# A change to a kernel

A Trainium2 kernel in Tile. Each change is traced through the code before it is run; then its result is given, and at the end why.

## The inputs

From the reference program:

~~~python
D_MODEL = 1024
BATCH = 1
SEQ = 1024
DEPTH = 1
N_META = 16
HEAD_DIM = 64
ATTN_HEADS = (D_MODEL // 2) // HEAD_DIM
KV_HEADS = 2
GQA_GROUP = ATTN_HEADS // KV_HEADS
ATTN_WIDTH = ATTN_HEADS * HEAD_DIM
KV_WIDTH = KV_HEADS * HEAD_DIM
LRU_WIDTH = D_MODEL // 2
LRU_BLOCKS = 8
LRU_BLOCK = LRU_WIDTH // LRU_BLOCKS
LRU_C = 8.0
CONV_WIDTH = 4
WINDOW = 128
BLOCK = 128
PAD = BLOCK - N_META
MIX_WIDTH = ATTN_WIDTH + LRU_WIDTH
IN_WIDTH = ATTN_WIDTH + 2 * KV_WIDTH + 2 * LRU_WIDTH
D_FF = 4 * D_MODEL
EPS = 1e-6
NEG = -1e30
kernel_name = "hymba_griffin_swa_sink_hybrid"
_drawn_inputs = setup_inputs
def setup_inputs(seed: int = 0) -> dict:
    key = jax.random.key(seed)
    ks = jax.random.split(key, 20)
    f32 = jnp.float32
    def nrm(k, shape, scale):
        return jax.random.normal(k, shape, f32) * scale
    u = jax.random.uniform(ks[10], (DEPTH, LRU_WIDTH), f32, 0.9, 0.999)
    a0 = u ** (1.0 / LRU_C)
    lru_lambda = jnp.log(a0) - jnp.log1p(-a0)
    return {
        "x": nrm(ks[0], (BATCH, SEQ, D_MODEL), 1.0),
        "meta_tokens": nrm(ks[1], (N_META, D_MODEL), 1.0),
        "g_pre_mix": 1.0 + nrm(ks[2], (DEPTH, D_MODEL), 0.05),
        "w_in": nrm(ks[3], (DEPTH, D_MODEL, IN_WIDTH), D_MODEL ** -0.5),
        "conv_w": nrm(ks[4], (DEPTH, CONV_WIDTH, LRU_WIDTH), CONV_WIDTH ** -0.5),
        "conv_b": nrm(ks[5], (DEPTH, LRU_WIDTH), 0.01),
        "w_a": nrm(ks[6], (DEPTH, LRU_BLOCKS, LRU_BLOCK, LRU_BLOCK), LRU_BLOCK ** -0.5),
        "b_a": nrm(ks[7], (DEPTH, LRU_WIDTH), 0.01),
        "w_x": nrm(ks[8], (DEPTH, LRU_BLOCKS, LRU_BLOCK, LRU_BLOCK), LRU_BLOCK ** -0.5),
        "b_x": nrm(ks[9], (DEPTH, LRU_WIDTH), 0.01),
        "lru_lambda": lru_lambda,
        "attn_sinks": nrm(ks[11], (DEPTH, ATTN_HEADS), 0.5),
        "w_out": nrm(ks[12], (DEPTH, MIX_WIDTH, D_MODEL), MIX_WIDTH ** -0.5),
        "g_post_mix": 1.0 + nrm(ks[13], (DEPTH, D_MODEL), 0.05),
        "g_pre_ffn": 1.0 + nrm(ks[14], (DEPTH, D_MODEL), 0.05),
        "w_ff1": nrm(ks[15], (DEPTH, D_MODEL, D_FF), D_MODEL ** -0.5),
        "w_ff2": nrm(ks[16], (DEPTH, D_FF, D_MODEL), D_FF ** -0.5),
        "g_post_ffn": 1.0 + nrm(ks[17], (DEPTH, D_MODEL), 0.05),
    }
def setup_inputs(seed=0):
    import zlib
    import numpy as np
    out = dict(_drawn_inputs(seed))
    spreads = {}
    factors = {'b_a': 33.567, 'b_x': 25.66, 'attn_sinks': 8.0}
    for name, (base, spread) in spreads.items():
        noise = np.random.default_rng([zlib.crc32(name.encode()), seed]).standard_normal(out[name].shape)
        drawn = base * np.exp(spread * noise) if base else spread * noise
        out[name] = __import__('jax').numpy.asarray(drawn.astype(out[name].dtype))
    for name, factor in factors.items():
        out[name] = (out[name] * factor).astype(out[name].dtype)
    return out
~~~

## The kernel

This version passes the check below.

~~~python
import math
from contextlib import ExitStack, contextmanager
import concourse.bass as bass
import concourse.tile as tile
from concourse import mybir
from concourse.masks import make_identity
from concourse._compat import with_exitstack
F32 = mybir.dt.float32
F32R = mybir.dt.float32r
AF = mybir.ActivationFunctionType
ALU = mybir.AluOpType
PSUM = bass.MemoryType.PSUM
DRAM = bass.MemoryType.DRAM
P = 128
D = 1024
KC = D // P
T = 1024
NMETA = 16
TT = T + NMETA
HD = 64
NPAIR = 4
NLRU = 4
DFF = 4096
NFF = DFF // P
EPS = 1e-6
NEG = -1e30
FILL_LAG = 1000
Q_COL, K_COL, V_COL, X_COL, Y_COL = 0, 512, 640, 768, 1280
@with_exitstack
def hybrid_layer(
    ctx: ExitStack,
    tc: tile.TileContext,
    x, meta_tokens, g_pre_mix, w_in, conv_w, conv_b, w_a, b_a, w_x, b_x,
    lru_lambda, attn_sinks, w_out, g_post_mix, g_pre_ffn, w_ff1, w_ff2,
    g_post_ffn, out,
):
    nc = tc.nc
    x, out = x[0], out[0]
    w_in, w_out, w_ff1, w_ff2 = w_in[0], w_out[0], w_ff1[0], w_ff2[0]
    const = ctx.enter_context(tc.tile_pool(name="const", bufs=1))
    small = ctx.enter_context(tc.tile_pool(name="small", bufs=4))
    slab = ctx.enter_context(tc.tile_pool(name="slab", bufs=1))
    ps = ctx.enter_context(tc.tile_pool(name="ps", bufs=2, space=PSUM))
    dpool = ctx.enter_context(tc.tile_pool(name="dpool", bufs=1, space=DRAM))
    bufs = {"raw": 2, "ws": 4, "a": 16, "b": 17, "c": 8, "d": 4, "e": 2}
    uid = [0]
    def slot(tag, shape, dt=F32):
        uid[0] += 1
        return slab.tile(shape, dt, tag=tag, name=f"{tag}{uid[0]}", bufs=bufs[tag])
    def pair(tag, shape):
        return slot(tag, shape, F32R), slot(tag, shape, F32R)
    def bank(tag, shape=(P, 512)):
        uid[0] += 1
        return ps.tile(list(shape), F32, tag=tag, name=f"ps_{tag}{uid[0]}")
    def f32(ap):
        return ap.bitcast(F32)
    @contextmanager
    def deferred(n):
        tc.cur_priority += n
        yield
        tc.cur_priority -= n
    last_lut = [None]
    def lut(*args, **kwargs):
        ins = nc.scalar.activation(*args, **kwargs).ins
        if last_lut[0] is not None:
            tc.add_manual_dep(
                ins, last_lut[0],
                mybir.DependencyInfo(
                    mybir.DependencyClass.NoSync, mybir.DependencyReason.DATA
                ),
                reason="lut",
            )
        last_lut[0] = ins.name
    def split(hi, lo, src, eng=None):
        if eng is None:
            nc.scalar.copy(hi, src)
        else:
            eng.tensor_copy(hi, src)
        nc.vector.tensor_tensor(lo, src, f32(hi), op=ALU.subtract)
    def split_scaled(hi, lo, src, scale):
        nc.scalar.activation(hi, src, AF.Copy, scale=scale)
        nc.vector.scalar_tensor_tensor(
            lo, src, scale, f32(hi), op0=ALU.mult, op1=ALU.subtract
        )
    def mm3(dst, lhs, rhs, start, stop):
        (lh, ll), (rh, rl) = lhs, rhs
        nc.tensor.matmul(dst, lh, rh, start=start, stop=False, skip_group_check=True)
        nc.tensor.matmul(dst, lh, rl, start=False, stop=False, skip_group_check=True)
        nc.tensor.matmul(dst, ll, rh, start=False, stop=stop, skip_group_check=True)
    ident = const.tile([P, P], F32, name="ident")
    make_identity(nc, ident)
    meta_t = slot("d", [NMETA, D])
    nc.sync.dma_start(meta_t, meta_tokens)
    xt = []
    def load_x(i):
        t_ = slot("c", [P, D])
        nc.sync.dma_start(t_, x[i * P : (i + 1) * P, :])
        xt.append(t_)
    load_x(0)
    load_x(1)
    g_r = slot("e", [16, P])
    nc.sync.dma_start(g_r[0:8, :], g_pre_mix.rearrange("o (k p) -> (o k) p", p=P))
    nc.sync.dma_start(g_r[8:16, :], g_pre_ffn.rearrange("o (k p) -> (o k) p", p=P))
    gcol = const.tile([P, 16], F32, name="gcol")
    pg = bank("o")
    nc.tensor.transpose(pg[:, :16], g_r, ident[:16, :16])
    nc.vector.tensor_copy(gcol, pg[:, :16])
    g_mix_col, g_ffn_col = gcol[:, 0:8], gcol[:, 8:16]
    half_pow = const.tile([P, 1], F32, name="half_pow")
    nc.gpsimd.memset(half_pow, -0.5)
    def rstd_of(ssq_parts, n=P):
        ms = small.tile([P, 1], F32, name="ms", tag="ms")
        if len(ssq_parts) == 1:
            nc.gpsimd.tensor_scalar(ms[:n], ssq_parts[0], EPS, None, op0=ALU.add)
        else:
            nc.vector.scalar_tensor_tensor(
                ms[:n], ssq_parts[0], EPS, ssq_parts[1], op0=ALU.add, op1=ALU.add
            )
        rs = small.tile([P, 1], F32, name="rs", tag="rs")
        nc.gpsimd.tensor_tensor(rs[:n], ms[:n], half_pow[:n], op=ALU.pow)
        return rs[:n]
    def load_cols(cols, tag="ws"):
        raw = slot("raw", [P, KC, P])
        o = 0
        for c0, n in cols:
            w, lo = c0
            nc.sync.dma_start(
                raw[:, :, o : o + n],
                w[:, lo : lo + n].rearrange("(k p) c -> p k c", p=P),
            )
            o += n
        hi, lo_ = pair(tag, [P, KC, P])
        split(hi, lo_, raw)
        return hi, lo_
    def w_q(j):
        return load_cols(
            [((w_in, Q_COL + HD * j), HD), ((w_in, Q_COL + HD * (j + 4)), HD)]
        )
    def w_x_chunk(c):
        return load_cols([((w_in, X_COL + P * c), P)])
    def w_y_chunk(c):
        return load_cols([((w_in, Y_COL + P * c), P)])
    u = [pair("a", [P, TT]) for _ in range(KC)]
    RMS_SC = 1.0 / math.sqrt(D)
    def norm_rows(src, n):
        xn = slot("d", [P, D])
        ssq = small.tile([P, 1], F32, name="ssq", tag="ssq")
        nc.scalar.activation(xn[:n], src, AF.Square, scale=RMS_SC, accum_out=ssq[:n])
        rs = rstd_of([ssq[:n]], n)
        nc.vector.tensor_scalar(xn[:n], src, rs, None, op0=ALU.mult)
        return xn
    def project(w, pieces, sink):
        wh, wl = w
        for t0, n in pieces:
            acc = bank("acc")
            for kc in range(KC):
                uh, ul = u[kc]
                mm3(
                    acc[:, :n], (wh[:, kc, :], wl[:, kc, :]),
                    (uh[:, t0 : t0 + n], ul[:, t0 : t0 + n]),
                    kc == 0, kc == KC - 1,
                )
            sink(acc[:, :n], t0, n)
    ALL = [(0, 272), (272, 256), (528, 256), (784, 256)]
    REAL2 = [(16, 512), (528, 512)]
    zero = slot("ws", [P, 384])
    nc.vector.memset(zero, 0.0)
    km = const.tile([P, 3, P], F32R, name="km")
    vm = const.tile([P, 2, P], F32R, name="vm")
    nc.vector.tensor_copy(km.rearrange("p a b -> p (a b)"), zero)
    nc.vector.tensor_copy(vm.rearrange("p a b -> p (a b)"), zero[:, :256])
    flip = [0]
    def normed(b):
        rows = [(meta_t, NMETA)] if b == 0 else []
        rows += [(xt[2 * b], P), (xt[2 * b + 1], P)]
        return [(norm_rows(s[:m], m), m) for s, m in rows]
    def transposed(b, xn):
        t0, n = ALL[b]
        for kc in range(KC):
            flip[0] += 1
            pt = bank(("pt", "o", "s")[flip[0] % 3])
            o = 0
            for s, m in xn:
                nc.tensor.transpose(
                    pt[:, o : o + m], s[:m, kc * P : (kc + 1) * P], ident[:m, :m]
                )
                o += m
            uh, ul = u[kc]
            split_scaled(
                uh[:, t0 : t0 + n], ul[:, t0 : t0 + n], pt[:, :n],
                g_mix_col[:, kc : kc + 1],
            )
    def fetch(cols, tag="raw"):
        raw = slot(tag, [P, KC, P])
        o = 0
        for lo, n in cols:
            nc.sync.dma_start(
                raw[:, :, o : o + n],
                w_in[:, lo : lo + n].rearrange("(k p) c -> p k c", p=P),
            )
            o += n
        return raw
    def split_w(raw, tag="ws"):
        hi, lo_ = pair(tag, [P, KC, P])
        split(hi, lo_, raw)
        return hi, lo_
    xn = normed(0)
    rk = fetch([(K_COL, P)])
    rv = fetch([(V_COL, P)])
    rq = fetch([(Q_COL, HD), (Q_COL + 4 * HD, HD)], "e")
    load_x(2)
    load_x(3)
    rx = fetch([(X_COL, P)], "e")
    for i in range(4, 8):
        load_x(i)
    wk = split_w(rk, "b")
    wv = split_w(rv, "b")
    transposed(0, xn)
    wq = split_w(rq)
    wx = split_w(rx)
    nsink = const.tile([P, 8], F32, name="nsink")
    nc.sync.dma_start(nsink, attn_sinks[0].partition_broadcast(P))
    prm_r = slot("d", [8, 512])
    nc.sync.dma_start(prm_r[0:4, :], conv_w[0])
    for i, src in enumerate((conv_b, b_a, b_x, lru_lambda)):
        nc.sync.dma_start(prm_r[4 + i : 5 + i, :], src)
    khh = [slot("b", [P, T], F32R) for _ in range(2)]
    kl = slot("b", [P, T], F32R)
    vk = [slot("b", [P, 8, P], F32R) for _ in range(2)]
    HALF = (slice(0, HD), slice(HD, P))
    vt = slot("c", [P, TT])
    def put_k(hh, lo, src):
        for h in range(2):
            r, o = HALF[h], HALF[1 - h]
            nc.scalar.copy(hh[h][r], src[r])
            nc.vector.tensor_copy(hh[h][o], src[r])
            nc.vector.tensor_tensor(lo[r], src[r], f32(hh[h][r]), op=ALU.subtract)
    def sink_k(acc, t0, n):
        o = 0
        if t0 == 0:
            m = slice(0, NMETA)
            put_k([km[:, 0, m], km[:, 1, m]], km[:, 2, m], acc[:, m])
            o = NMETA
        c = slice(t0 + o - NMETA, t0 - NMETA + n)
        put_k([khh[0][:, c], khh[1][:, c]], kl[:, c], acc[:, o:])
    def sink_v(acc, t0, n):
        nc.scalar.copy(vt[:, t0 : t0 + n], acc)
    def new_q():
        q = pair("b", [P, T])
        def sink_q(acc, t0, n):
            c = slice(t0 - NMETA, t0 - NMETA + n)
            for h in range(2):
                r, o = HALF[h], HALF[1 - h]
                split_scaled(q[h][r, c], q[h][o, c], acc[r], HD ** -0.5)
        return q, sink_q
    def new_x(tag="d"):
        xr = slot(tag, [P, TT])
        def sink_x(acc, t0, n):
            nc.scalar.copy(xr[:, t0 : t0 + n], acc)
        return xr, sink_x
    q0, sink_q0 = new_q()
    xr0, sink_x0 = new_x("c")
    for b in range(4):
        if b:
            transposed(b, normed(b))
        piece = [ALL[b]]
        project(wk, piece, sink_k)
        project(wv, piece, sink_v)
        project(wq, piece if b else [(16, 256)], sink_q0)
        project(wx, piece, sink_x0)
    prm = const.tile([P, NLRU, 8], F32, name="prm")
    pp = bank("o")
    for c in range(NLRU):
        nc.tensor.transpose(
            pp[:, c * 8 : (c + 1) * 8], prm_r[:, c * P : (c + 1) * P], ident[:8, :8]
        )
    nc.vector.tensor_copy(prm.rearrange("p a b -> p (a b)"), pp[:, :32])
    nc.vector.tensor_scalar(nsink, nsink, -1.0, None, op0=ALU.mult)
    mask = const.tile([P, 256], F32, name="mask")
    nc.gpsimd.memset(mask, 0.0)
    nc.gpsimd.affine_select(
        out=mask[:, 0:P], in_=mask[:, 0:P], pattern=[[1, P]], compare_op=ALU.is_gt,
        fill=NEG, base=0, channel_multiplier=-1,
    )
    nc.gpsimd.affine_select(
        out=mask[:, P:256], in_=mask[:, P:256], pattern=[[-1, P]],
        compare_op=ALU.is_ge, fill=NEG, base=0, channel_multiplier=1,
    )
    mask1 = const.tile([P, 256], F32, name="mask1")
    nc.gpsimd.memset(mask1[:, 0:P], NEG)
    nc.gpsimd.memset(mask1[:, 0:NMETA], 0.0)
    nc.gpsimd.affine_select(
        out=mask1[:, 0:NMETA], in_=mask1[:, 0:NMETA], pattern=[[1, NMETA]],
        compare_op=ALU.is_gt, fill=NEG, base=P - NMETA, channel_multiplier=-1,
    )
    nc.gpsimd.tensor_copy(mask1[:, P:256], mask[:, P:256])
    lam = prm[:, :, 7]
    sm = [const.tile([P, NLRU], F32, name=f"sm{i}") for i in range(5)]
    base_e = const.tile([P, NLRU], F32, name="base_e")
    nc.vector.memset(base_e, math.e)
    nabs, ee, sv, s2, acc4 = sm
    nc.vector.scalar_tensor_tensor(nabs, lam, -1.0, lam, op0=ALU.mult, op1=ALU.min)
    nc.gpsimd.tensor_tensor(ee, base_e, nabs, op=ALU.pow)
    nc.vector.tensor_scalar(sv, ee, 2.0, None, op0=ALU.add)
    nc.vector.reciprocal(sv, sv)
    nc.vector.tensor_tensor(sv, sv, ee, op=ALU.mult)
    nc.vector.tensor_tensor(s2, sv, sv, op=ALU.mult)
    nc.vector.tensor_scalar(acc4, s2, 1.0 / 15, 1.0 / 13, op0=ALU.mult, op1=ALU.add)
    for k in (11, 9, 7, 5, 3, 1):
        nc.vector.tensor_tensor(acc4, acc4, s2, op=ALU.mult)
        nc.vector.tensor_scalar(acc4, acc4, 1.0 / k, None, op0=ALU.add)
    nc.vector.tensor_tensor(acc4, acc4, sv, op=ALU.mult)
    nc.vector.tensor_scalar(sv, lam, -1.0, 0.0, op0=ALU.mult, op1=ALU.max)
    nc.vector.scalar_tensor_tensor(sv, acc4, 2.0, sv, op0=ALU.mult, op1=ALU.add)
    m8sp = const.tile([P, NLRU], F32, name="m8sp")
    m4sp = const.tile([P, NLRU], F32, name="m4sp")
    nc.vector.tensor_scalar(m8sp, sv, -8.0, None, op0=ALU.mult)
    nc.vector.tensor_scalar(m4sp, sv, -4.0, None, op0=ALU.mult)
    def put_v(dst, src):
        for h in range(2):
            hi, lo = dst[h][..., HALF[h]], dst[h][..., HALF[1 - h]]
            split(hi, lo, src[..., HALF[h]])
    pv = bank("o")
    nc.tensor.transpose(pv[:NMETA, :P], vt[:, :NMETA], ident)
    put_v([vm[:NMETA, 0, :], vm[:NMETA, 1, :]], pv[:NMETA, :P])
    for b in range(2):
        pv = bank("pt", (P, 4, P))
        for i in range(4):
            o = NMETA + (4 * b + i) * P
            nc.tensor.transpose(pv[:, i, :], vt[:, o : o + P], ident)
        put_v([vk[0][:, 4 * b : 4 * b + 4, :], vk[1][:, 4 * b : 4 * b + 4, :]], pv)
    at = [[None] * 4 for _ in range(2)]
    def at_pair(cp):
        for half in range(2):
            at[half][cp] = pair("b", [P, 2, 512])
    def scores(j, half, q):
        sn = [slot("c", [P, 4, 257]) for _ in range(2)]
        negm = small.tile([P, 2, 4], F32, name="negm", tag="negm")
        den = small.tile([P, 2, 4], F32, name="den", tag="den")
        rden = small.tile([P, 2, 4], F32, name="rden", tag="rden")
        for h in range(2):
            nc.vector.tensor_copy(
                sn[h][:, :, 256], nsink[:, j + 4 * h : j + 4 * h + 1].to_broadcast([P, 4])
            )
        for bp in range(2):
            for h in range(2):
                r = HALF[h]
                sp_ = bank("s", (P, 2, 256))
                def qk(dst, b, hi, lo):
                    c = slice(b * P, (b + 1) * P)
                    nc.tensor.matmul(
                        dst, q[h][:, c], hi, start=True, stop=False,
                        skip_group_check=True,
                    )
                    nc.tensor.matmul(
                        dst, q[h][r, c], lo[r], start=False, stop=True,
                        skip_group_check=True,
                    )
                for i in range(2):
                    b = 4 * half + 2 * bp + i
                    if b == 0:
                        qk(sp_[:, i, 0:P], b, km[:, h, :], km[:, 2, :])
                        qk(sp_[:, i, P:256], b, khh[h][:, 0:P], kl[:, 0:P])
                    else:
                        c = slice((b - 1) * P, (b + 1) * P)
                        qk(sp_[:, i, :], b, khh[h][:, c], kl[:, c])
                for i in range(2):
                    b = 4 * half + 2 * bp + i
                    k = 2 * bp + i
                    nc.vector.tensor_tensor_reduce(
                        out=sn[h][:, k, 0:256], in0=sp_[:, i, :],
                        in1=mask1 if b == 0 else mask, scale=-1.0,
                        scalar=nsink[:, j + 4 * h : j + 4 * h + 1],
                        op0=ALU.add, op1=ALU.min, accum_out=negm[:, h, k : k + 1],
                    )
                    lut(
                        sn[h][:, k, :], sn[h][:, k, :], AF.Exp, scale=-1.0,
                        bias=negm[:, h, k : k + 1], accum_out=den[:, h, k : k + 1],
                    )
        for h in range(2):
            nc.vector.reciprocal(rden[:, h, :], den[:, h, :])
            for k in range(4):
                nc.vector.tensor_scalar(
                    sn[h][:, k, 0:256], sn[h][:, k, 0:256], rden[:, h, k : k + 1],
                    None, op0=ALU.mult,
                )
        return sn
    def attend(j, half, sn):
        flat = [t_.rearrange("p a b -> p (a b)") for t_ in sn]
        for h in range(2):
            ph, pl = pair("c", [P, 1024])
            for bp in range(2):
                pt = bank("pt")
                for i in range(2):
                    for s in range(2):
                        o = (2 * i + s) * P
                        nc.tensor.transpose(
                            pt[:, o : o + P],
                            sn[h][:, 2 * bp + i, s * P : (s + 1) * P], ident,
                        )
                c = slice(512 * bp, 512 * bp + 512)
                split(ph[:, c], pl[:, c], pt)
            po = bank("o")
            def av(kb, oc, n, pc, first, last):
                v = vm[:, h, :] if kb == 0 else vk[h][:, kb - 1, :]
                for k, p_ in enumerate((ph, pl)):
                    nc.tensor.matmul(
                        po[:, oc : oc + n], v, p_[:, pc : pc + n],
                        start=first and k == 0, stop=last and k == 1,
                        skip_group_check=True,
                    )
            kb0 = 4 * half
            av(kb0, 0, P, 0, True, False)
            for i in range(3):
                av(kb0 + 1 + i, i * P, 256, P + 256 * i, False, False)
            av(kb0 + 4, 3 * P, P, 7 * P, False, True)
            r, o = HALF[h], HALF[1 - h]
            part, whole = flat[h][r, 0:512], flat[0][r, 512:1024]
            nc.scalar.copy(part, po[o, :])
            nc.vector.tensor_tensor(whole, po[r, :], part, op=ALU.add)
        ah, al = at[half][j // 2]
        split(ah[:, j % 2, :], al[:, j % 2, :], flat[0][:, 512:1024])
    xc = [None] * NLRU
    def conv(c, xr, tag="d"):
        y = slot(tag, [P, TT])
        nc.vector.tensor_scalar(
            y, xr, prm[:, c, 3:4], prm[:, c, 4:5], op0=ALU.mult, op1=ALU.add
        )
        for k in (2, 1, 0):
            s = 3 - k
            nc.vector.scalar_tensor_tensor(
                y[:, s:], xr[:, : TT - s], prm[:, c, k : k + 1], y[:, s:],
                op0=ALU.mult, op1=ALU.add,
            )
        xc[c] = y
    ys = [None] * NLRU
    def fill_q(j):
        def run(w):
            q, sink = new_q()
            project(w, REAL2, sink)
            qs[j] = q
        return run
    def fill_x(c):
        def run(w):
            xr, sink = new_x()
            project(w, ALL, sink)
            conv(c, xr, "b" if c == 3 else "d")
        return run
    def fill_y(c):
        def run(w):
            y = slot("b" if c == 1 else "d", [P, T])
            def sink(acc, t0, n):
                nc.vector.tensor_copy(y[:, t0 - NMETA : t0 - NMETA + n], acc)
            project(w, REAL2, sink)
            ys[c] = y
        return run
    qs = [q0] + [None] * 3
    conv(0, xr0)
    fills = []
    for kind, j in (("q", 1), ("x", 1), ("q", 2), ("x", 2), ("x", 3), ("q", 3)):
        if kind == "q":
            fills.append((lambda j=j: w_q(j), fill_q(j)))
        else:
            fills.append((lambda j=j: w_x_chunk(j), fill_x(j)))
    for c in range(NLRU):
        fills.append((lambda c=c: w_y_chunk(c), fill_y(c)))
    loaded = [fills[0][0]()]
    def next_fill():
        i = len(loaded) - 1
        if i + 1 < len(fills):
            loaded.append(fills[i + 1][0]())
        else:
            loaded.append(None)
        fills[i][1](loaded[i])
    prev = None
    for j in range(NPAIR):
        for half in range(2):
            if j % 2 == 0 and half == 0:
                at_pair(j // 2)
            sn = scores(j, half, qs[j])
            if True:
                with deferred(FILL_LAG):
                    next_fill()
            if prev is not None:
                attend(*prev)
            prev = (j, half, sn)
    attend(*prev)
    graw = slot("e", [P, 2, NLRU, P])
    nc.gpsimd.memset(graw, 0.0)
    for i, w in enumerate((w_a, w_x)):
        for s in range(2):
            r = slice(HD * s, HD * s + HD)
            nc.sync.dma_start(
                graw[r, i, :, r], w[0, s::2].rearrange("n c d -> c n d")
            )
    gh = slot("e", [P, 2, NLRU, P], F32R)
    gl = slot("b", [P, 2, NLRU, P], F32R)
    split(gh, gl, graw)
    rg = [None] * NLRU
    def gates(c):
        ch, cl = pair("b", [P, TT])
        split(ch, cl, xc[c])
        rg[c] = []
        for i in range(2):
            t_ = slot("c", [P, TT])
            for t0, n in ((0, 348), (348, 348), (696, 344)):
                flip[0] += 1
                acc = bank(("s", "pt", "o")[flip[0] % 3])
                mm3(
                    acc[:, :n], (gh[:, i, c, :], gl[:, i, c, :]),
                    (ch[:, t0 : t0 + n], cl[:, t0 : t0 + n]), True, True,
                )
                lut(
                    t_[:, t0 : t0 + n], acc[:, :n], AF.Sigmoid,
                    bias=prm[:, c, 5 + i : 6 + i],
                )
            rg[c].append(t_)
        nc.vector.tensor_tensor(t_, t_, xc[c], op=ALU.mult)
    av = [None] * NLRU
    def decay(c):
        r = rg[c][0]
        av[c] = slot("b", [P, TT])
        lut(av[c], r, AF.Exp, scale=m8sp[:, c : c + 1])
        lut(r, r, AF.Tanh, scale=m4sp[:, c : c + 1])
    def recur(c):
        r, gi = rg[c]
        lut(r, r, AF.Sqrt, scale=-1.0)
        nc.vector.scalar_tensor_tensor(r, av[c], 1.0, r, op0=ALU.add, op1=ALU.mult)
        nc.vector.tensor_tensor(gi, gi, r, op=ALU.mult)
        nc.vector.tensor_tensor_scan(r, av[c], gi, 0.0, op0=ALU.mult, op1=ALU.add)
    def rec_out(c, half):
        o = 512 * half
        y, h = ys[c][:, o : o + 512], rg[c][0]
        lut(y, y, AF.Gelu_apprx_tanh)
        nc.vector.tensor_tensor(y, y, h[:, NMETA + o : NMETA + o + 512], op=ALU.mult)
        ah, al = at[half][2 + c // 2]
        split(ah[:, c % 2, :], al[:, c % 2, :], y)
    wo_raw = [None] * KC
    def load_wo(kc, tag):
        raw = slot(tag, [P, D])
        if kc < 4:
            nc.sync.dma_start(raw[0:HD, :], w_out[HD * kc : HD * kc + HD, :])
            o = HD * (kc + 4)
            nc.sync.dma_start(raw[HD:P, :], w_out[o : o + HD, :])
        else:
            nc.sync.dma_start(raw, w_out[P * kc : P * kc + P, :])
        wo_raw[kc] = raw
    wo = [None] * KC
    def split_wo(kc, tag, eng=None):
        wo[kc] = pair(tag, [P, D])
        split(wo[kc][0], wo[kc][1], wo_raw[kc], eng)
    for c in range(NLRU):
        gates(c)
    for _ in range(2):
        next_fill()
    for cs in ((0, 1), (2, 3)):
        for c in cs:
            decay(c)
        for c in cs:
            recur(c)
    load_wo(0, "raw")
    load_wo(1, "raw")
    for kc in range(2, 4):
        load_wo(kc, "d")
    split_wo(0, "ws", nc.vector)
    for kc in range(1, 4):
        split_wo(kc, "a")
    for cp in (2, 3):
        at[0][cp] = pair("b", [P, 2, 512])
    for c in range(NLRU):
        rec_out(c, 0)
    for kc in range(4, KC):
        load_wo(kc, ("raw", "d")[kc % 2])
        split_wo(kc, "a")
    for cp in (2, 3):
        at[1][cp] = pair("b", [P, 2, 512])
    for c in range(NLRU):
        rec_out(c, 1)
    gmix_b = slot("e", [P, D])
    nc.scalar.dma_start(gmix_b, g_post_mix[0].partition_broadcast(P))
    gffn_b = slot("e", [P, D])
    nc.scalar.dma_start(gffn_b, g_post_ffn[0].partition_broadcast(P))
    h_dram = dpool.tile([T, D], F32, name="h_dram")
    u2 = [[], []]
    u2_tags = ("c", "b")
    w1 = [None] * NFF
    def load_w1(f):
        w1[f] = load_cols([((w_ff1, P * f), P)])
    def out_mm(t, po, kcs):
        half, o = t // 4, (t % 4) * P
        s = slice(o, o + P)
        for n in range(2):
            c = slice(512 * n, 512 * n + 512)
            for kc in kcs:
                ah, al = at[half][kc // 2]
                mm3(
                    po[n], (ah[:, kc % 2, s], al[:, kc % 2, s]),
                    (wo[kc][0][:, c], wo[kc][1][:, c]), kc == 0, kc == KC - 1,
                )
    def out_banks(t):
        tag = ("pt", "o", "acc", "s")[t if t < 4 else 2 + t % 2]
        return [bank(tag), bank(tag)]
    def out_norm(t, po):
        xr = slot("d", [P, D])
        nc.sync.dma_start(xr, x[t * P : (t + 1) * P, :])
        h = slot("d", [P, D])
        ssq = [small.tile([P, 1], F32, name=f"sq{n}", tag=f"sq{n}") for n in range(2)]
        for n in range(2):
            c = slice(512 * n, 512 * n + 512)
            nc.scalar.activation(
                h[:, c], po[n], AF.Square, scale=RMS_SC, accum_out=ssq[n]
            )
        rs = rstd_of(ssq)
        for n in range(2):
            c = slice(512 * n, 512 * n + 512)
            nc.vector.scalar_tensor_tensor(
                h[:, c], po[n], rs, gmix_b[:, c], op0=ALU.mult, op1=ALU.mult
            )
        nc.vector.tensor_tensor(h, h, xr, op=ALU.add)
        nc.sync.dma_start(h_dram[t * P : (t + 1) * P, :], h)
        ssq2 = small.tile([P, 1], F32, name="ssq", tag="ssq")
        nc.scalar.activation(xr, h, AF.Square, scale=RMS_SC, accum_out=ssq2)
        rs2 = rstd_of([ssq2])
        nc.vector.tensor_scalar(xr, h, rs2, None, op0=ALU.mult)
        return xr
    def u2_tiles(t, xn):
        half = t // 4
        if not u2[half]:
            u2[half] = [pair(u2_tags[half], [P, 2, 512]) for _ in range(KC // 2)]
        o = (t % 4) * P
        for k4 in range(0, KC, 4):
            flip[0] += 1
            pt = bank(("pt", "o")[flip[0] % 2], (P, 4, P))
            for i in range(4):
                kc = k4 + i
                nc.tensor.transpose(pt[:, i, :], xn[:, kc * P : (kc + 1) * P], ident)
            for i in range(4):
                kc = k4 + i
                hh, ll = u2[half][kc // 2]
                split_scaled(
                    hh[:, kc % 2, o : o + P], ll[:, kc % 2, o : o + P], pt[:, i, :],
                    g_ffn_col[:, kc : kc + 1],
                )
    pos = [out_banks(t) for t in range(4)]
    for t in range(4):
        out_mm(t, pos[t], range(4))
    prev = None
    for t in range(8):
        if t == 6:
            load_w1(0)
        if t < 4:
            out_mm(t, pos[t], range(4, KC))
            xn = out_norm(t, pos[t])
        else:
            po = out_banks(t)
            out_mm(t, po, range(KC))
            xn = out_norm(t, po)
        if prev is not None:
            u2_tiles(t - 1, prev)
        prev = xn
    load_w1(1)
    u2_tiles(7, prev)
    ft = [None] * NFF
    w2 = [None] * NFF
    def ffn1(f, half):
        wh, wl = w1[f]
        if ft[f] is None:
            ft[f] = pair("a", [P, T])
        acc = bank("acc")
        for kc in range(KC):
            hh, ll = u2[half][kc // 2]
            mm3(
                acc, (wh[:, kc, :], wl[:, kc, :]), (hh[:, kc % 2, :], ll[:, kc % 2, :]),
                kc == 0, kc == KC - 1,
            )
        rt = slot("d", [P, 2, 512])
        nc.scalar.activation(rt[:, 0, :], acc, AF.Relu)
        nc.vector.tensor_tensor(rt[:, 1, :], rt[:, 0, :], rt[:, 0, :], op=ALU.mult)
        c = slice(512 * half, 512 * half + 512)
        split(ft[f][0][:, c], ft[f][1][:, c], rt[:, 1, :])
    def load_w2(f):
        raw = slot("raw", [P, D])
        nc.sync.dma_start(raw, w_ff2[P * f : P * f + P, :])
        w2[f] = pair("a", [P, D])
        split(w2[f][0], w2[f][1], raw)
    facc = [None] * 8
    def ffn2(group, t, first):
        if first:
            facc[t] = slot("b", [P, D])
        pf = []
        for n in range(2):
            flip[0] += 1
            acc = bank(("pt", "o", "s")[flip[0] % 3])
            c = slice(512 * n, 512 * n + 512)
            s = slice(t * P, (t + 1) * P)
            for i, f in enumerate(group):
                mm3(
                    acc, (ft[f][0][:, s], ft[f][1][:, s]),
                    (w2[f][0][:, c], w2[f][1][:, c]), i == 0, i == len(group) - 1,
                )
            if first:
                nc.scalar.copy(facc[t][:, c], acc)
            else:
                nc.vector.tensor_tensor(facc[t][:, c], acc, facc[t][:, c], op=ALU.add)
            pf.append(acc)
        return pf
    def finish(t, pf):
        h = slot("d", [P, D])
        nc.sync.dma_start(h, h_dram[t * P : (t + 1) * P, :])
        o = slot("d", [P, D])
        acc = facc[t]
        ssq = [small.tile([P, 1], F32, name=f"sq{n}", tag=f"sq{n}") for n in range(2)]
        cols = [slice(512 * n, 512 * n + 512) for n in range(2)]
        for n, c in enumerate(cols):
            nc.scalar.activation(
                pf[n], acc[:, c], AF.Square, scale=RMS_SC, accum_out=ssq[n]
            )
            nc.vector.tensor_tensor(o[:, c], acc[:, c], gffn_b[:, c], op=ALU.mult)
        rs = rstd_of(ssq)
        for c in cols:
            nc.vector.scalar_tensor_tensor(
                o[:, c], o[:, c], rs, h[:, c], op0=ALU.mult, op1=ALU.add
            )
            nc.sync.dma_start(out[t * P : (t + 1) * P, c], o[:, c])
    groups = [[2 * i, 2 * i + 1] for i in range(14)] + [[28, 29, 30, 31]]
    ffn1(0, 0)
    ffn1(1, 0)
    ffn1(0, 1)
    load_w1(2)
    ffn1(1, 1)
    for gi, g in enumerate(groups):
        for f in g:
            load_w2(f)
        if gi + 1 < len(groups):
            nf = groups[gi + 1][0]
            if nf + 1 < NFF:
                load_w1(nf + 1)
            for half in range(2):
                ffn1(nf, half)
        for t in range(8):
            pf = ffn2(g, t, gi == 0)
            if gi == len(groups) - 1:
                finish(t, pf)
        if gi + 1 < len(groups):
            for f in groups[gi + 1][1:]:
                if f + 1 < NFF:
                    load_w1(f + 1)
                for half in range(2):
                    ffn1(f, half)
_INS = ['x', 'meta_tokens', 'g_pre_mix', 'w_in', 'conv_w', 'conv_b', 'w_a', 'b_a', 'w_x',
        'b_x', 'lru_lambda', 'attn_sinks', 'w_out', 'g_post_mix', 'g_pre_ffn', 'w_ff1',
        'w_ff2', 'g_post_ffn']
_OUTS = [((1, 1024, 1024), 'float32')]
def kernel(**inputs):
    import numpy as _np
    import concourse.bacc as _bacc
    import concourse.tile as _tile
    from concourse import mybir as _mybir
    from concourse.bass_utils import run_bass_kernel_spmd as _run
    nc = _bacc.Bacc(
        "TRN2", target_bir_lowering=False, num_devices=1, dynamic_dma_scratch_size=1024
    )
    arrays, args = {}, []
    for name in _INS:
        a = _np.ascontiguousarray(inputs[name])
        arrays[f"in_{name}_dram"] = a
        args.append(nc.dram_tensor(f"in_{name}_dram", a.shape, _mybir.dt.from_np(a.dtype), kind="ExternalInput").ap())
    for i, (shape, dtype) in enumerate(_OUTS):
        dt = _mybir.dt.from_np(_np.dtype(dtype))
        args.append(nc.dram_tensor(f"out_{i}_dram", shape, dt, kind="ExternalOutput").ap())
    with _tile.TileContext(nc, schedule_with_timeline_sim=True) as tc:
        hybrid_layer(tc, *args)
    r = _run(nc, [arrays], core_ids=[0])
    got = tuple(r.results[0][f"out_{i}_dram"] for i in range(len(_OUTS)))
    return got[0]
~~~

## The check

Each version is built for the chip and then run in the instruction-level simulator with its race detector on. The run must end, and the outputs must be finite and agree with the reference within bounds. A version can fail by a data race, a semaphore race, a deadlock, NaN or inf, wrong values, a read of memory that it has not written, or a refusal by the build. The simulator fills memory that was never written with NaN and refuses most reads of bytes that still belong to an earlier tile. Tile gives a tile its slot at its first write; tiles of one tag take their slots in the order in which the code first writes them, while other ready work may be reordered; a deadlock over slots is found when the kernel is built.

## Change 1, to the kernel above

~~~diff
--- before.py
+++ after.py
@@ -578,14 +578,9 @@
         rec_out(c, 1)
     gmix_b = slot("e", [P, D])
     nc.scalar.dma_start(gmix_b, g_post_mix[0].partition_broadcast(P))
-    gffn_b = slot("e", [P, D])
-    nc.scalar.dma_start(gffn_b, g_post_ffn[0].partition_broadcast(P))
     h_dram = dpool.tile([T, D], F32, name="h_dram")
-    u2 = [[], []]
-    u2_tags = ("c", "b")
-    w1 = [None] * NFF
-    def load_w1(f):
-        w1[f] = load_cols([((w_ff1, P * f), P)])
+    t4_dram = dpool.tile([P, 2, 4, 512], F32R, name="t4_dram")
+    u2f = [[None] * 4 for _ in range(2)]
     def out_mm(t, po, kcs):
         half, o = t // 4, (t % 4) * P
         s = slice(o, o + P)
@@ -625,8 +620,8 @@
         return xr
     def u2_tiles(t, xn):
         half = t // 4
-        if not u2[half]:
-            u2[half] = [pair(u2_tags[half], [P, 2, 512]) for _ in range(KC // 2)]
+        if u2f[half][0] is None:
+            u2f[half] = [slot("c", [P, 2, 512]) for _ in range(4)]
         o = (t % 4) * P
         for k4 in range(0, KC, 4):
             flip[0] += 1
@@ -636,18 +631,92 @@
                 nc.tensor.transpose(pt[:, i, :], xn[:, kc * P : (kc + 1) * P], ident)
             for i in range(4):
                 kc = k4 + i
-                hh, ll = u2[half][kc // 2]
-                split_scaled(
-                    hh[:, kc % 2, o : o + P], ll[:, kc % 2, o : o + P], pt[:, i, :],
-                    g_ffn_col[:, kc : kc + 1],
-                )
+                dst = u2f[half][kc // 2][:, kc % 2, o : o + P]
+                g = g_ffn_col[:, kc : kc + 1]
+                if i % 2:
+                    nc.vector.tensor_scalar(dst, pt[:, i, :], g, None, op0=ALU.mult)
+                else:
+                    nc.scalar.activation(dst, pt[:, i, :], AF.Copy, scale=g)
+    w1v = w_ff1.rearrange("(b k p) c -> b p k c", b=2, p=P)
+    def w1_load(dst, b, p, a0, a1):
+        c0 = 256 * p
+        nc.sync.dma_start(dst, w1v[b][:, :, c0 + P * a0 : c0 + P * a1])
+    def combine(dst, x0, x1, op):
+        nc.vector.tensor_tensor(dst, x0, x1, op=op)
+    def operand(tiles):
+        pairs = []
+        for t_ in tiles:
+            hi, lo = pair("b", [P, 2, 512])
+            split(hi, lo, t_)
+            pairs.append((hi, lo))
+        return pairs
+    def product(acc, w, op, first):
+        wh, wl = w
+        for kc in range(4):
+            hh, ll = op[kc // 2]
+            mm3(
+                acc, (wh[:, kc, :], wl[:, kc, :]), (hh[:, kc % 2, :], ll[:, kc % 2, :]),
+                first and kc == 0, kc == 3,
+            )
+    LO, HI = slice(0, P), slice(P, 2 * P)
+    r1_tile = [None]
+    def prep_a(p):
+        r0 = slot("raw", [P, 4, 256])
+        w1_load(r0, 0, p, 0, 2)
+        if p % 2 == 0:
+            r1_tile[0] = slot("d", [P, 2, 4, P])
+        s2 = r1_tile[0][:, p % 2]
+        w1_load(s2, 1, p, 1, 2)
+        a11, a21 = r0[:, :, LO], r0[:, :, HI]
+        combine(s2, a21, s2, ALU.add)
+        combine(s2, s2, a11, ALU.subtract)
+        combine(a21, a11, a21, ALU.subtract)
+        hi, lo = pair("ws", [P, 4, 256])
+        split(hi, lo, r0)
+        hl = slot("e", [P, 2, 4, P], F32R)
+        split(hl[:, 0], hl[:, 1], s2)
+        return (
+            (hi[:, :, LO], lo[:, :, LO]), (hl[:, 0], hl[:, 1]),
+            (hi[:, :, HI], lo[:, :, HI]),
+        )
+    def prep_b(p):
+        r0 = slot("raw", [P, 4, 256])
+        w1_load(r0, 0, p, 0, 2)
+        r1 = slot("e", [P, 4, 256])
+        w1_load(r1, 1, p, 0, 2)
+        combine(r1[:, :, LO], r1[:, :, LO], r0[:, :, LO], ALU.add)
+        combine(r1[:, :, HI], r1[:, :, HI], r0[:, :, HI], ALU.add)
+        combine(r1[:, :, LO], r1[:, :, LO], r1[:, :, HI], ALU.subtract)
+        hi, lo = pair("ws", [P, 4, 256])
+        split(hi, lo, r1)
+        return (hi[:, :, HI], lo[:, :, HI]), (hi[:, :, LO], lo[:, :, LO])
+    def prep_c(p):
+        r1 = slot("raw", [P, 4, 256])
+        w1_load(r1, 1, p, 0, 2)
+        hi, lo = pair("ws", [P, 4, 256])
+        split(hi, lo, r1)
+        return (hi[:, :, LO], lo[:, :, LO]), (hi[:, :, HI], lo[:, :, HI])
+    fb = {k: [None] * 8 for k in ("11", "12", "21", "22")}
+    FTAG = {
+        "11": ["d", "b"] * 3 + ["b"] * 2, "12": ["a"] * 8, "21": ["a"] * 8, "22": ["c"] * 8,
+    }
+    def block(k, p):
+        q = p // 2
+        if fb[k][q] is None:
+            fb[k][q] = slot(FTAG[k][q], [P, 2, 512])
+        return fb[k][q][:, p % 2, :]
+    def activate(k, q):
+        t_ = fb[k][q]
+        nc.scalar.activation(t_, t_, AF.Relu)
+        nc.scalar.activation(t_, t_, AF.Square)
     pos = [out_banks(t) for t in range(4)]
     for t in range(4):
         out_mm(t, pos[t], range(4))
     prev = None
+    wa = {}
     for t in range(8):
         if t == 6:
-            load_w1(0)
+            wa[0] = prep_a(0)
         if t < 4:
             out_mm(t, pos[t], range(4, KC))
             xn = out_norm(t, pos[t])
@@ -658,95 +727,169 @@
         if prev is not None:
             u2_tiles(t - 1, prev)
         prev = xn
-    load_w1(1)
+        if t == 5:
+            b11 = operand(u2f[0][0:2])
+    wa[1] = prep_a(1)
+    ya = {}
+    def p1(p):
+        ya[p] = bank(("acc", "s")[p // 2 % 2])
+        product(ya[p], wa[p][0], b11, True)
+        nc.scalar.copy(block("11", p), ya[p])
     u2_tiles(7, prev)
-    ft = [None] * NFF
-    w2 = [None] * NFF
-    def ffn1(f, half):
-        wh, wl = w1[f]
-        if ft[f] is None:
-            ft[f] = pair("a", [P, T])
-        acc = bank("acc")
-        for kc in range(KC):
-            hh, ll = u2[half][kc // 2]
-            mm3(
-                acc, (wh[:, kc, :], wl[:, kc, :]), (hh[:, kc % 2, :], ll[:, kc % 2, :]),
-                kc == 0, kc == KC - 1,
-            )
-        rt = slot("d", [P, 2, 512])
-        nc.scalar.activation(rt[:, 0, :], acc, AF.Relu)
-        nc.vector.tensor_tensor(rt[:, 1, :], rt[:, 0, :], rt[:, 0, :], op=ALU.mult)
-        c = slice(512 * half, 512 * half + 512)
-        split(ft[f][0][:, c], ft[f][1][:, c], rt[:, 1, :])
-    def load_w2(f):
-        raw = slot("raw", [P, D])
-        nc.sync.dma_start(raw, w_ff2[P * f : P * f + P, :])
-        w2[f] = pair("a", [P, D])
-        split(w2[f][0], w2[f][1], raw)
-    facc = [None] * 8
-    def ffn2(group, t, first):
-        if first:
-            facc[t] = slot("b", [P, D])
-        pf = []
+    p1(0)
+    p1(1)
+    t3 = [slot("a", [P, 2, 512]) for _ in range(2)]
+    t2 = [slot("a", [P, 2, 512]) for _ in range(2)]
+    for i in range(2):
+        combine(t3[i], u2f[1][2 + i], u2f[1][i], ALU.subtract)
+    for i in range(2):
+        combine(t2[i], t3[i], u2f[0][i], ALU.add)
+    ot2 = operand(t2)
+    ot3 = operand(t3)
+    for i in range(2):
+        combine(u2f[1][i], u2f[1][i], u2f[0][i], ALU.subtract)
+        combine(t2[i], u2f[0][2 + i], t2[i], ALU.subtract)
+        hl = pair("a", [P, 2, 512])
+        split(*hl, t2[i])
         for n in range(2):
-            flip[0] += 1
-            acc = bank(("pt", "o", "s")[flip[0] % 3])
-            c = slice(512 * n, 512 * n + 512)
-            s = slice(t * P, (t + 1) * P)
-            for i, f in enumerate(group):
-                mm3(
-                    acc, (ft[f][0][:, s], ft[f][1][:, s]),
-                    (w2[f][0][:, c], w2[f][1][:, c]), i == 0, i == len(group) - 1,
-                )
-            if first:
-                nc.scalar.copy(facc[t][:, c], acc)
-            else:
-                nc.vector.tensor_tensor(facc[t][:, c], acc, facc[t][:, c], op=ALU.add)
-            pf.append(acc)
-        return pf
-    def finish(t, pf):
+            nc.sync.dma_start(t4_dram[:, n, 2 * i : 2 * i + 2, :], hl[n])
+    for p in range(16):
+        if p + 2 < 16:
+            wa[p + 2] = prep_a(p + 2)
+        product(ya[p], wa[p][1], ot2, False)
+        nc.scalar.copy(block("12", p), ya[p])
+        if p + 2 < 16:
+            p1(p + 2)
+        product(ya[p], wa[p][2], ot3, False)
+        nc.scalar.copy(block("21", p), ya[p])
+    wb = {0: prep_b(0)}
+    ot1 = operand(u2f[1][0:2])
+    ob22 = operand(u2f[1][2:4])
+    yb = {}
+    def p5(p):
+        yb[p] = bank(("pt", "o")[p % 2])
+        product(yb[p], wb[p][0], ot1, True)
+        nc.vector.tensor_tensor(block("22", p), yb[p], block("21", p), op=ALU.add)
+    p5(0)
+    for p in range(16):
+        if p + 1 < 16:
+            wb[p + 1] = prep_b(p + 1)
+            p5(p + 1)
+        if p == 15:
+            wc = {0: prep_c(0)}
+        product(yb[p], wb[p][1], ob22, False)
+        nc.vector.tensor_tensor(block("12", p), yb[p], block("12", p), op=ALU.add)
+        if p % 2:
+            activate("22", p // 2)
+            activate("12", p // 2)
+        if p == 2:
+            ob21 = operand(u2f[0][2:4])
+    ot4 = [pair("b", [P, 2, 512]) for _ in range(2)]
+    for i in range(2):
+        for n in range(2):
+            nc.sync.dma_start(ot4[i][n], t4_dram[:, n, 2 * i : 2 * i + 2, :])
+    w2v = w_ff2.rearrange("(q s a p) (b c) -> q a b p s c", s=2, a=2, p=P, b=2)
+    ADD, SUB = ALU.add, ALU.subtract
+    PLAN = [
+        (("12", "22", ADD), ((0, 0),), (("1", 0, 1.0), ("1", 1, -1.0))),
+        (("12", "11", SUB), ((0, 0), (0, 1), ADD), (("1", 1, 1.0),)),
+        (("11", "22", ADD), ((0, 0), (1, 1), ADD), (("0", 0, 1.0), ("1", 1, 1.0))),
+        (("11",), ((0, 1), (1, 1), SUB), (("0", 1, 1.0), ("1", 1, 1.0))),
+        (("22",), ((1, 0), (0, 0), SUB), (("0", 0, 1.0), ("1", 0, 1.0))),
+        (("11", "21", ADD), ((1, 1),), (("0", 0, -1.0), ("0", 1, 1.0))),
+        (("21", "22", SUB), ((1, 0), (1, 1), ADD), (("0", 0, 1.0),)),
+    ]
+    def prep_2(i, q):
+        fx, wx, _ = PLAN[i]
+        raws = []
+        for n, (a, b) in enumerate(wx[:2]):
+            r = slot(("raw", "e")[n], [P, 2, 512])
+            nc.sync.dma_start(r, w2v[q, a, b])
+            raws.append(r)
+        if len(wx) == 3:
+            combine(raws[0], raws[0], raws[1], wx[2])
+        wh, wl = pair("ws", [P, 2, 512])
+        split(wh, wl, raws[0])
+        if len(fx) == 3:
+            f = slot("b", [P, 2, 512])
+            combine(f, fb[fx[0]][q], fb[fx[1]][q], fx[2])
+        else:
+            f = fb[fx[0]][q]
+        fh, fl = pair("b", [P, 2, 512])
+        split(fh, fl, f)
+        return fh, fl, wh, wl
+    facc = {}
+    steps = [(i, q) for i in range(7) for q in range(8)]
+    ready = {}
+    yc = {}
+    for p in range(16):
+        if p + 1 < 16:
+            wc[p + 1] = prep_c(p + 1)
+        if p == 15:
+            ready[steps[0]] = prep_2(*steps[0])
+        y2 = bank(("acc", "s")[p % 2])
+        product(y2, wc[p][0], ob21, True)
+        nc.vector.tensor_tensor(block("11", p), y2, block("11", p), op=ALU.add)
+        y4 = bank(("pt", "o")[p % 2])
+        product(y4, wc[p][1], ot4, True)
+        nc.vector.tensor_tensor(block("21", p), y4, block("21", p), op=ALU.add)
+        if p % 2:
+            activate("11", p // 2)
+            activate("21", p // 2)
+    def finish(t, gffn_b):
         h = slot("d", [P, D])
         nc.sync.dma_start(h, h_dram[t * P : (t + 1) * P, :])
-        o = slot("d", [P, D])
-        acc = facc[t]
+        o = slot("a", [P, D])
+        acc = facc[str(t // 4), t % 4]
         ssq = [small.tile([P, 1], F32, name=f"sq{n}", tag=f"sq{n}") for n in range(2)]
         cols = [slice(512 * n, 512 * n + 512) for n in range(2)]
         for n, c in enumerate(cols):
             nc.scalar.activation(
-                pf[n], acc[:, c], AF.Square, scale=RMS_SC, accum_out=ssq[n]
-            )
+                o[:, c], acc[:, c], AF.Square, scale=RMS_SC, accum_out=ssq[n]
+            )
+        rs = rstd_of(ssq)
+        for n, c in enumerate(cols):
             nc.vector.tensor_tensor(o[:, c], acc[:, c], gffn_b[:, c], op=ALU.mult)
-        rs = rstd_of(ssq)
-        for c in cols:
             nc.vector.scalar_tensor_tensor(
                 o[:, c], o[:, c], rs, h[:, c], op0=ALU.mult, op1=ALU.add
             )
             nc.sync.dma_start(out[t * P : (t + 1) * P, c], o[:, c])
-    groups = [[2 * i, 2 * i + 1] for i in range(14)] + [[28, 29, 30, 31]]
-    ffn1(0, 0)
-    ffn1(1, 0)
-    ffn1(0, 1)
-    load_w1(2)
-    ffn1(1, 1)
-    for gi, g in enumerate(groups):
-        for f in g:
-            load_w2(f)
-        if gi + 1 < len(groups):
-            nf = groups[gi + 1][0]
-            if nf + 1 < NFF:
-                load_w1(nf + 1)
-            for half in range(2):
-                ffn1(nf, half)
-        for t in range(8):
-            pf = ffn2(g, t, gi == 0)
-            if gi == len(groups) - 1:
-                finish(t, pf)
-        if gi + 1 < len(groups):
-            for f in groups[gi + 1][1:]:
-                if f + 1 < NFF:
-                    load_w1(f + 1)
-                for half in range(2):
-                    ffn1(f, half)
+    written = set()
+    for n, (i, q) in enumerate(steps):
+        if n + 1 < len(steps):
+            ready[steps[n + 1]] = prep_2(*steps[n + 1])
+        fh, fl, wh, wl = ready.pop((i, q))
+        if q == 0:
+            accs = [bank(("acc", "s", "pt", "o")[j]) for j in range(4)]
+        for s_ in range(2):
+            for j in range(4):
+                c = slice(j * P, (j + 1) * P)
+                mm3(
+                    accs[j], (fh[:, s_, c], fl[:, s_, c]), (wh[:, s_, :], wl[:, s_, :]),
+                    q == 0 and s_ == 0, q == 7 and s_ == 1,
+                )
+        if q < 7:
+            continue
+        for j in range(4):
+            for half, b, sign in PLAN[i][2]:
+                if (half, j) not in facc:
+                    facc[half, j] = slot("b" if half == "1" else "a", [P, D])
+                dst = facc[half, j][:, 512 * b : 512 * b + 512]
+                if (half, j, b) not in written:
+                    written.add((half, j, b))
+                    nc.scalar.activation(dst, accs[j], AF.Copy, scale=sign)
+                elif sign > 0:
+                    nc.vector.tensor_tensor(dst, accs[j], dst, op=ALU.add)
+                else:
+                    nc.vector.tensor_tensor(dst, dst, accs[j], op=ALU.subtract)
+        if i == 4:
+            gffn_b = slot("a", [P, D])
+            nc.scalar.dma_start(gffn_b, g_post_ffn[0].partition_broadcast(P))
+            for j in range(4):
+                finish(4 + j, gffn_b)
+        if i == 6:
+            for j in range(4):
+                finish(j, gffn_b)
 _INS = ['x', 'meta_tokens', 'g_pre_mix', 'w_in', 'conv_w', 'conv_b', 'w_a', 'b_a', 'w_x',
         'b_x', 'lru_lambda', 'attn_sinks', 'w_out', 'g_post_mix', 'g_pre_ffn', 'w_ff1',
         'w_ff2', 'g_post_ffn']
~~~

### Trace

1. The hunks in the diff's order:
   - `gffn_b` leaves tag e, `u2` and `load_w1` go, and `t4_dram` (DRAM, F32R) and `u2f` are new.
   - `u2_tiles` now writes eight F32 tiles in tag c.
   - New helpers: `w1_load`, `combine`, `operand` (b), `product`, `prep_a` (raw, d, ws, e), `prep_b`, `prep_c`, `block` (d, b, a, c) and `activate`.
   - The t loop gains `prep_a(0)` at t=6 and `b11` after t=5.
   - FFN1 becomes three passes over 16 column pairs, with banks acc/s, then pt/o, then all four. T4 takes a round trip through DRAM.
   - FFN2 becomes seven products over eight q, followed by `finish`.

2. Does pass A compute the right terms? Name the blocks A(a,b), with a the 128-column half of the pair and b the K half. `s2` becomes A21+A22-A11 (S2) and `a21` becomes A11-A21 (S3). On the other side `t3` = B22-B12 and `t2` = t3+B11. For p=0, `ya[0]` holds A11·B11 and is copied to "11". S2·T2 is added and copied to "12", then S3·T3 is added and copied to "21". These are P1, U2 and U3.

3. Do passes B and C finish the four blocks? `prep_b` gives S1 = A22+A21 and S4 = A12+A11-S1. "22" = S1·T1 + U3. `yb` + S4·B22 is added to "12", giving C12. In pass C, A12·B21 goes into "11". The T4 tile is `combine(t2[i], u2f[0][2 + i], t2[i], ALU.subtract)`, which is B21-T2 = -T4, so the ADD into "21" has the right sign. "22" reads "21" in pass B, before pass C changes it. `activate("22", ...)` runs at odd p, after both halves of q are written; `p5(p+1)` belongs to q+1. The algebra closes.

4. Is `start=False` after a `stop=True` and a read safe? The Trainium skill's PSUM page says that `last_mm` has no observable effect and that a synchronised read in mid-group is allowed. Each `ya[p]` fills one bank: p=0,1 acc; 2,3 s; 4 acc again. Only the bank's own first matmul has `start`, so no other group clears its bits. `p1(4)` is written in iteration 2, after ya[0]'s last read in iteration 0.

5. FFN2 signs. The left blocks are A11="11", A12="21", A21="12" and A22="22". `PLAN` gives (A21+A22)B11, (A21-A11)(B11+B12), (A11+A22)(B11+B22), A11(B12-B22), A22(B21-B11), (A11+A12)B22 and (A12-A22)(B21+B22). The targets match classic Strassen: C22 gets -M0+M1+M2+M3 and C21 gets M0+M4, both done at i=4 when `finish(4 + j)` runs. C11 and C12 end at i=6. The row index 512q+256s+128a+p agrees with `w2v`. The first write to each target is a copy with its sign, so no unwritten facc bytes are read.

6. Slots of b (17). In pass A: b11 4, ot2 4, ot3 4, and "11" tiles q=1,3,5,6,7 make 5, total 17. In pass B: 5+ot1 4+ob22 4+ob21 4 = 17. In pass C: 5+4+4, plus 3 for `prep_2`, is 16. In FFN2: 5, facc 4, operands up to 5. b fits.

7. Slots of d (4). At t=6: previous xn, the new `xr`, `h` and r1_tile make 4. In pass A: "11" q=0,2,4 plus one r1_tile is 4, and each r1_tile is dead after its split. In `finish` one slot remains for `h` until "11" is released, so successive `h` tiles take turns.

8. Slots of a (16). "12" and "21" take 8+8, after t2, t3 and the T4 pairs are dead. In FFN2 "12" is last read by `prep_2(1, 7)`, before facc "0" first appears at i=2. Then "21" 8, facc 4, gffn_b 1 and one or more `o` fit.
   Slots of c (8): the eight u2f tiles give way to "22". Two are released by T1, two by ot1, two by ob22 and two by ob21 at p=2. "22" q=6 is not written until `p5(12)`.

9. Slots of e (2) and ws (4). `prep_a(2)` comes in the code before `product(ya[0], wa[0][1], ot2, False)`, while wa[0] and wa[1] hold both e and all four ws slots. Is that a cycle? The two pending products on wa[0] need ot2, ot3, ya[0] and a slots for "12" and "21", none of which comes from `prep_a(2)`. They are ready work that may go ahead, and they release the slots. gmix_b leaves e after `out_norm(7)`, before `prep_a(1)` writes. At t=6 wo[0] holds two ws and `prep_a(0)` takes two. No cycle is found.

10. Operands of the new DMAs. Weight loads are F32 to F32 with equal shapes: `r0` [128,4,256], `s2` [128,4,128], `w2v[q, a, b]` [128,2,512]. The T4 trip differs: `t4_dram = dpool.tile([P, 2, 4, 512], F32R, ...)`, and `hl = pair("a", [P, 2, 512])`, where `pair` makes both tiles F32R. The store is `nc.sync.dma_start(t4_dram[:, n, 2 * i : 2 * i + 2, :], hl[n])`. Shapes agree at i=0, n=0: [128,2,512] each way.

11. Are both ends F32R acceptable on this queue? The Trainium skill's DMA page ("SWDGE vs HWDGE vs iDMA") says that a float32r source is read as float32, so a float32r destination always casts. It also says that a cast during DMA belongs to GpSimd's software path only, and that this is enforced at build time. The equal declared dtypes therefore do not make this a plain copy. The issuer is `nc.sync`, a hardware-generated queue, and no `bitcast` or `f32(...)` stands on either operand. The first such instruction is i=0, n=0.

12. Does any older DMA do the same? The kernel's other DMAs, `h_dram`, `raw`, `graw`, `xr` and `gmix_b` among them, have F32 at both ends. F32R tiles were written only by copy, activation or vector ops, so nothing in the old code met this rule. The reload `nc.sync.dma_start(ot4[i][n], t4_dram[...])` has an F32R destination too and meets it a second time. The order of DRAM bytes from store to reload is tracked through the pool tile, so no race is seen there.

13. Weighing. Algebra, banks and slots hold as counted, with b exactly full. The fault that stands is the F32R destination on a sync DMA. It is met while the instructions are being built, before slot scheduling or any run, on every schedule. The forecast is a refusal by the build; the remaining doubt is whether the builder treats F32R to F32R as a plain copy after all.

Verdict before the run: the build refuses it (chance of passing: 23 in 100).

### Result

The version was refused by the build.

~~~text
ValueError: only gpsimd can initiate dmas that cast (dtypes that differ, or float32r to float32r), but attempted to cast in_=AP(tensor=Tile(name='a485_3757', shape=VecI64([128, 2, 512]), dtype=dt.float32r, base_partition=0, manual_sbuf_range=None, manual_base_name=None, donated_from=None), offset=0, ap=[[1024, 128], [512, 2], [1, 512]], const_val=None, runtime_checks=(), dep_tracking_offset=None) to out=AP(tensor=Tile(name='t4_dram_2938', shape=VecI64([128, 2, 4, 512]), dtype=dt.float32r, base_partition=0, manual_sbuf_range=None, manual_base_name=None, donated_from=None), offset=0, ap=[[4096, 128], [512, 2], [1, 512]], const_val=None, runtime_checks=(), dep_tracking_offset=None)
  line 915, in kernel: hybrid_layer(tc, *args)
  line 755, in hybrid_layer: nc.sync.dma_start(t4_dram[:, n, 2 * i : 2 * i + 2, :], hl[n])
~~~

## Trying a fix

Step 11 found it. The source `a485_3757` [128, 2, 512] is `hl[0]` and the target `t4_dram_2938` [128, 2, 4, 512], both float32r on `nc.sync`. Step 12's reload into `ot4` has the same slip; storing F32 `t2[i]` and splitting after the reload mends both.

~~~diff
--- before.py
+++ after.py
@@ -580,5 +580,5 @@
     nc.scalar.dma_start(gmix_b, g_post_mix[0].partition_broadcast(P))
     h_dram = dpool.tile([T, D], F32, name="h_dram")
-    t4_dram = dpool.tile([P, 2, 4, 512], F32R, name="t4_dram")
+    t4_dram = dpool.tile([P, 4, 512], F32, name="t4_dram")
     u2f = [[None] * 4 for _ in range(2)]
     def out_mm(t, po, kcs):
@@ -750,8 +750,5 @@
         combine(u2f[1][i], u2f[1][i], u2f[0][i], ALU.subtract)
         combine(t2[i], u2f[0][2 + i], t2[i], ALU.subtract)
-        hl = pair("a", [P, 2, 512])
-        split(*hl, t2[i])
-        for n in range(2):
-            nc.sync.dma_start(t4_dram[:, n, 2 * i : 2 * i + 2, :], hl[n])
+        nc.sync.dma_start(t4_dram[:, 2 * i : 2 * i + 2, :], t2[i])
     for p in range(16):
         if p + 2 < 16:
@@ -785,8 +782,8 @@
         if p == 2:
             ob21 = operand(u2f[0][2:4])
-    ot4 = [pair("b", [P, 2, 512]) for _ in range(2)]
+    t4 = [slot("b", [P, 2, 512]) for _ in range(2)]
     for i in range(2):
-        for n in range(2):
-            nc.sync.dma_start(ot4[i][n], t4_dram[:, n, 2 * i : 2 * i + 2, :])
+        nc.sync.dma_start(t4[i], t4_dram[:, 2 * i : 2 * i + 2, :])
+    ot4 = operand(t4)
     w2v = w_ff2.rearrange("(q s a p) (b c) -> q a b p s c", s=2, a=2, p=P, b=2)
     ADD, SUB = ALU.add, ALU.subtract
~~~

Both transfers become F32 to F32, and `operand` makes the F32R pair with the same `split`, so the values stay. Tag a loses four tiles. Tag b gains two short-lived ones: the four slots of `ot1` take both `t4` tiles and the first pair, the first split frees one, and `ob22` frees more after p=15. No deadlock follows by that count. A slot or accuracy fault elsewhere, hidden by the refusal, remains possible. Chance of passing: 77 in 100.

The patched version passed the check.

The run confirms that float32 copies at both transfers close the refusal and that no other fault stops the patched version in the check; it was not run on a chip. The patch cures the fault for the check: the split now follows the reload. It gives up splitting before the spill, and needs two more short-lived tiles of tag b. Store and reload were mended together, so the run tested neither alone.

## Why change 1 failed

The deciding rule is in the message and on the Trainium skill's DMA page: only GpSimd may issue a casting DMA, and a float32r destination always casts, because a float32r source is read as float32. Before the change, float32r tiles were written on chip by compute engines and read there by them, and no DMA had one as its destination.

On a chip. The build refuses this version, so no program exists and nothing reaches a chip.

The trace in hindsight. The forecast was right, and step 11 decided it. One detail is false: step 5 says that C11 and C12 both end at i=6, but `PLAN` last adds to C12, the target ("0", 1), at i=5, and only C11 ends at i=6. Both are complete when `finish(j, gffn_b)` runs for the first half, so the forecast does not depend on it. The counts of b hold: 4+4+4+5 = 17 in pass A and 5+4+4+4 = 17 in pass B. The result settles the doubt left in step 13: equal F32R dtypes do not pass as a plain copy. The patched version keeps the order of `prep_a(2)` before the pending products, and its pass bears out step 9 on that point under this check.

To carry over. When a change spills a float32r tile to DRAM and reloads it, check both DMAs separately: a float32r destination counts as a cast even from float32r, and only GpSimd may issue it, so in any DMA on the sync queue the destination must not be float32r. Float32 at both ends, as in the patch, passes.
